# A change to a kernel

A Trainium2 kernel in raw Bass. Each change is traced through the code before it is run; then its result is given, and at the end why.

## The inputs

From the reference program:

~~~python
D_MODEL = 1024
BATCH = 1
SEQ = 1024
DEPTH = 1
HEAD_DIM = 64
N_HEADS_DIL = D_MODEL // (2 * HEAD_DIM)
N_HEADS_NA = D_MODEL // (2 * HEAD_DIM)
WIDTH_DIL = N_HEADS_DIL * HEAD_DIM
WIDTH_NA = N_HEADS_NA * HEAD_DIM
MIX_WIDTH = WIDTH_DIL + WIDTH_NA
DIL_PATTERNS = ((128, 1), (512, 4), (2048, 16))
DIL_BLOCK = 64
GRID_W = 64
NA_WIN_ROWS = 8
NA_WIN_COLS = 16
NA_Q_ROWS = 4
NA_Q_COLS = 16
NA_K_COLS = 32
N_GROUPS = 4
EXPERTS_PER_GROUP = 4
N_EXPERTS = N_GROUPS * EXPERTS_PER_GROUP
TOP_K_EXPERT = 2
D_EXPERT = 256
RMS_EPS = 1e-6
NEG_INF = -1e30
D_MIX = D_MODEL
EPS = 1e-6
GLA_HEADS = 4
GLA_DV_TOTAL = D_MIX // 2
GLA_DK_TOTAL = GLA_DV_TOTAL // 2
GLA_DK = GLA_DK_TOTAL // GLA_HEADS
GLA_DV = GLA_DV_TOTAL // GLA_HEADS
GLA_LOW_RANK = 16
GLA_GATE_NORM = 16.0
GLA_CHUNK = 64
S5_WIDTH = D_MIX // 4
S5_GROUP = 16
S5_GROUPS = S5_WIDTH // S5_GROUP
S5_STATE = 64
S5_DT_MIN = 1e-3
S5_DT_MAX = 1e-1
RG_WIDTH = D_MIX // 4
RG_HEADS = 4
RG_HEAD_DIM = RG_WIDTH // RG_HEADS
def setup_inputs(seed=0):
    out = dict(first_inputs(seed))
    for name, value in second_inputs(seed + 1).items():
        if name != "x":
            out[name + "_2"] = value
    return out
def setup_inputs(seed=0):
    import zlib
    import numpy as np
    out = dict(_drawn_inputs(seed))
    spreads = {}
    factors = {'b_group': 5.342,
     'b_router': 3.451,
     's5_lambda_re_2': 200.0,
     's5_lambda_im_2': 34.92,
     's5_log_dt_2': 30.344,
     's5_c_re_2': 21.416,
     's5_b_re_2': 8.0,
     's5_b_im_2': 8.0,
     's5_c_im_2': 8.0}
    for name, (base, spread) in spreads.items():
        noise = np.random.default_rng([zlib.crc32(name.encode()), seed]).standard_normal(out[name].shape)
        drawn = base * np.exp(spread * noise) if base else spread * noise
        out[name] = __import__('jax').numpy.asarray(drawn.astype(out[name].dtype))
    for name, factor in factors.items():
        out[name] = (out[name] * factor).astype(out[name].dtype)
    return out
~~~

## The kernel

This version passes the check below. Parts that the changes do not touch are left out, as marked.

~~~python
import concourse.bass as bass
from concourse import mybir
from contextlib import ExitStack
import numpy as np
P = 128
S = 1024
D = 1024
NT = D // P
HALF = 512
DH = 64
NH = 16
NEG = -1e30
EPS = 1e-6
SLOTS = 4
# ... lines 15 to 17 left out
N_EXP, N_GRP, EPG = 16, 4, 4
F_EXP = 256
NBLK = 2 * S // P + N_EXP - 1
XPG = 6
XBUF = 3
FF = 22
# ... lines 24 to 29 left out
CH = 64
GLA_STEPS = [("o", 0), ("o", 1), ("sum", 0), ("o", 2), ("root", 0), ("sum", 1), ("o", 3), ("root", 1), ("sum", 2),
             ("root", 2), ("sum", 3), ("root", 3)]
NCH = S // CH
# ... lines 34 to 45 left out
    _at += _n
NCOL = _at
def key_tiles(h, i):
    if h < 8:
        return 0, 8
    return (max(i - 2, 0), min(i + 3, 8)) if 2 <= i <= 5 else ((0, 4) if i < 2 else (4, 8))
def build(nc, xT, params, w_in, w_out, w_moe, w_in2, w_out2, w_up, w_down, dil_strip, na_strip, s5_b, s5_c, out):
    f32, i32, u32 = mybir.dt.float32, mybir.dt.int32, mybir.dt.uint32
# ... lines 54 to 59 stand in the diff
            return ctx.enter_context(nc.sbuf_tensor(name, shape, dt))
        def sem(name):
            return ctx.enter_context(nc.semaphore(name))
        f32r = mybir.dt.float32r
        with ExitStack() as second:
            hTr = [second.enter_context(nc.sbuf_tensor(f"hT_part{t}", [P, S], f32r)) for t in range(NT)]
            Wr = [second.enter_context(nc.sbuf_tensor(f"work_part{t}", [P, S], f32r)) for t in range(37 + RING)]
        hT = sb("hT", [P, NT, S])
        W = sb("work", [P, 37, S])
        ring = sb("ring", [P, RING, NT * P])
        bT = W[:, 29:37, :]
        cst = sb("cst", [P, NCOL])
        small = sb("small", [P, 40, 8])
        s5p = sb("s5p", [P, 26, 8])
        sp4 = sb("sp4", [P, 2])
# ... lines 75 to 81 left out
        PS = [ctx.enter_context(nc.psum_tensor(f"ps{i}", [P, S], f32)) for i in range(SLOTS)]
        BHI = [Wr[29 + t][:, :] for t in range(NT)]
        WHI, WLO = [Wr[25][:, :], Wr[27][:, :]], [Wr[26][:, :], Wr[28][:, :]]
# ... lines 85 to 88 left out
            return cst[:, PCOLS[name] + c:PCOLS[name] + c + n]
        def mat(name, c=0, n=P):
            return cst[:, MCOLS[name] + c:MCOLS[name] + c + n]
        ones, ident = mat("ones"), mat("ident")
        w_loaded = [sem(f"w_loaded{i}") for i in range(RING)]
        mm_done = sem("mm_done")
        x_loaded = [sem(f"x_loaded{i}") for i in range(4)]
        cst_loaded = sem("cst_loaded")
# ... lines 97 to 102 stand in the diff
        block_loaded = [sem(f"block_loaded{i}") for i in range(2)]
        y_stored = [sem(f"y_stored{i}") for i in range(3)]
        y_gathered = [sem(f"y_gathered{i}") for i in range(4)]
        member_ready, rank_read, dispatch_ready, xtm_ready = (
            sem("member_ready"), sem("rank_read"), sem("dispatch_ready"), sem("xtm_ready"))
        xT_ready, up_ready, hT_ready, y_ready, ysum_ready = (
            sem("xT_ready"), sem("up_ready"), sem("hT_ready"), sem("y_ready"), sem("ysum_ready"))
        ysum_added = sem("ysum_added")
        out_stored = sem("out_stored")
        sq_ready, sq_used, std_ready, normed = sem("sq_ready"), sem("sq_used"), sem("std_ready"), sem("normed")
        eps_set = sem("eps_set")
        qk_parts = sem("qk_parts")
        whi_ready, wlo_ready = sem("whi_ready"), sem("wlo_ready")
        xn_ready, xhi_ready, xlo_ready = sem("xn_ready"), sem("xhi_ready"), sem("xlo_ready")
        prod_ready, ffhi_ready = sem("prod_ready"), sem("ffhi_ready")
        qkv_ready, vT_ready = sem("qkv_ready"), sem("vT_ready")
        inverse_ready, root_spread = sem("inverse_ready"), sem("root_spread")
        scores_ready, exp_done, pT_ready, heads_done, f_ready = (
            sem("scores_ready"), sem("exp_done"), sem("pT_ready"), sem("heads_done"), sem("f_ready"))
        h_ready = sem("h_ready")
        gdiff_ready, gexp_done, tdiff_ready, texp_done = (
            sem("gdiff_ready"), sem("gexp_done"), sem("tdiff_ready"), sem("texp_done"))
        silu_ready = sem("silu_ready")
        in2_ready = sem("in2_ready")
        qz_ready, onep_ready, s5v_ready, pool_link, s5c_ready = (sem(n) for n in ("qz_ready", "onep_ready", "s5v_ready", "pool_link", "s5c_ready"))
        conv_ready, gates_ready, tanh_ready, root_ready, ggate_ready, rg_ready = (
            sem("conv_ready"), sem("gates_ready"), sem("tanh_ready"), sem("root_ready"), sem("ggate_ready"), sem("rg_ready"))
        s5b_ready, s5bT_ready, s5x_ready, s5y_ready, s5g_ready, s5s_ready, s5_ready = (
            sem("s5b_ready"), sem("s5bT_ready"), sem("s5x_ready"), sem("s5y_ready"), sem("s5g_ready"), sem("s5s_ready"), sem("s5_ready"))
        s5in_ready, gk_biased, gexps_used, decay_ready, gk_abs, gk_exp, gk_ln, bc_ready, gexps, gprods, klT_ready, state_ready, intra_ready, o_ready, gsilu, gla_ready = (
            sem(n) for n in ("s5in_ready", "gk_biased", "gexps_used", "decay_ready", "gk_abs", "gk_exp", "gk_ln", "bc_ready", "gexps", "gprods", "klT_ready", "state_ready",
                             "intra_ready", "o_ready", "gsilu", "gla_ready"))
        conv0_ready, conv1_ready, gelu_ready, ffact_ready = (
            sem("conv0_ready"), sem("conv1_ready"), sem("gelu_ready"), sem("ffact_ready"))
        dve_link, act_link = sem("dve_link"), sem("act_link")
        scaled_ready = sem("scaled_ready")
# ... lines 139 to 161 left out
        def add_norm(src, gain, dst, scratch, tiles, use, root_use=None, parts=None):
            root_use = use + 1 if root_use is None else root_use
            norms.append(dict(src=src, gain=gain, dst=dst, scratch=scratch, tiles=tiles, use=use, sq0=sq_base[0],
                              index=len(norms), parts=parts, lo0=split_base[0], xn0=xn_base[0], root_use=root_use))
# ... lines 166 to 174 left out
        Wp = [W[:, t, :] for t in range(29)]
# ... lines 176 to 213 left out
        n_att2 = add_norm(Hp, "attn_norm", Bp, Wp[22:25], 8, take(2))
# ... lines 215 to 268 left out
        for m in range(8):
# ... lines 270 to 276 left out
            emptied[P_BU[m]] = emptied[P_BU[m] + 1] = (s5in_ready, m + 1)
# ... lines 278 to 291 left out
            emptied[P_UP[j] + 1] = (prod_ready, j + 1)
        unit_use = U_QKV + U_VT + [P_OUT + m for m in range(8)]
        unit_use += MAIN[0:16] + MAIN[17:19]
        unit_use += [P_OUT2 + m for m in range(8)]
        for what, i in FFN_STEPS:
            unit_use += [P_UP[i], P_UP[i] + 1] if what == "up" else [P_DOWN[i] + m for m in range(8)]
        Mp = Wp[25:29]
        PG_U, PG_RX, PG_RG, PG_Q, PG_K, PG_V, PG_G = 0, 2, 4, 6, 8, 10, 14
# ... lines 300 to 305 stand in the diff
        block = ctx.enter_context(nc.Block())
        ZERO = hT[:, 1, S - P:S]
        RV = {"L": (0, 160), "gd": (160, 32), "oh": (192, 32), "gm": (224, 8), "gw": (232, 8), "v4": (240, 32),
              "o1": (272, 32), "o2": (304, 32), "m1": (336, 8), "m2": (344, 8), "d1": (352, 8), "w1": (360, 8),
              "w2": (368, 8), "t4": (376, 32), "v4b": (408, 32), "c4": (440, 32), "tm": (472, 8), "gs": (480, 8),
              "t5": (488, 32), "nblk": (520, 16), "ends": (536, 16), "start": (552, 16), "fe": (568, NBLK), "fq": (600, NBLK),
              "s1": (640, 128), "s2": (768, 128), "member": (896, 128), "p1": (1024, 8), "p2": (1032, 8),
              "p1i": (1040, 8), "p2i": (1048, 8), "wait_i": (1056, NBLK), "page_i": (1088, NBLK), "ends_i": (1120, 16),
              "tot": (1152, 128), "base": (1280, 144), "cmp": (1424, 16 * NBLK), "ntok": (1936, 16)}
        routing = W[:, 8:10, :].rearrange("p a b -> p (a b)")
# ... lines 316 to 324 left out
        xw = W[:, 13:13 + XBUF * XPG, :].rearrange("p a b -> p (a b)")
        YG = [Wp[13 + i] for i in range(4)]
        @block.sync
        def _(sp):
            def experts():
                for e in range(N_EXP):
# ... lines 331 to 333 left out
                    if e == 1:
                        sp.wait_ge(normed, n_ffn["index"] + 1)
# ... lines 336 to 341 left out
                    sp.dma_start(xw[:, (e % XBUF) * XPG * S:(e % XBUF + 1) * XPG * S], w_moe[e]).then_inc(expert_dma[e % XBUF], 16)
# ... lines 343 to 372 left out
        SB = [hT[:, 4, :], hT[:, 5, :], W[:, 24, :]]
        PT = [hT[:, 6, :], hT[:, 7, :]]
        @block.gpsimd
        def _(pool):
            pool.memset(epsc[:], EPS).then_inc(eps_set, 1)
            pool.memset(zeros[:], 0.0).then_inc(eps_set, 1)
            def split(n):
# ... lines 380 to 387 left out
                pool.tensor_tensor(WLO[n % 2][:, 0:cols], w, WHI_F[n % 2][:, 0:cols], ALU.subtract).then_inc(wlo_ready, 1)
            for n in range(24):
                split(n)
            for h in range(NH):
# ... lines 392 to 403 left out
                pool.tensor_tensor(QS[h % 2][other, :], q[own, :], QS[h % 2][own, :].bitcast(f32), ALU.subtract).then_inc(qk_parts, 1)
                pool.tensor_tensor(KL[h % 2][own, :], k[own, :], KH[h % 2][own, :].bitcast(f32), ALU.subtract).then_inc(qk_parts, 1)
                pool.tensor_tensor(KL[h % 2][other, :], k[own, :], KH[h % 2][own, :].bitcast(f32), ALU.subtract).then_inc(qk_parts, 1)
# ... lines 407 to 440 left out
            pool.wait_ge(mm_done, done(use_y[NBLK - 1]))
            for tt in range(NT):
                for r, name in enumerate(("p1i", "p2i")):
                    k = (2 * tt + r) % 4
                    if tt >= 2:
                        pool.wait_ge(ysum_ready, tt - 1)
                    pool.indirect_dma_start(YG[k], None, y_slots, bass.IndirectOffsetOnAxis(ap=R(name)[:, tt:tt + 1].bitcast(u32), axis=0),
                                            bounds_check=NBLK * P - 1, oob_is_err=True).then_inc(y_gathered[k], 16)
# ... lines 449 to 454 stand in the diff
                ins.then_inc(pool_link, 1)
                pool.wait_ge(pool_link, links[0])
            for j in range(8):
                vr, vi, ec, es = VR[j % 2], VI[j % 2], EC[j % 2], ES[j % 2]
                pool.wait_ge(s5v_ready, j + 1)
                if j >= 1:
                    pool.wait_ge(s5x_ready, j)
                pool.tensor_tensor(QA, vi, es, ALU.mult)
                link(pool.tensor_tensor(QB, vr, es, ALU.mult))
                pool.tensor_tensor(vr, vr, ec, ALU.mult)
# ... lines 465 to 470 stand in the diff
        @block.tensor
        def _(pe):
            def slot(n):
                if n >= SLOTS:
                    pe.wait_ge(*emptied[n - SLOTS])
                return PS[n % SLOTS]
            def unit(u):
                pe.wait_ge(w_loaded[u % RING], 16 * (u // RING + 1))
                return ring[:, u % RING, :]
            def column_tile(u, n, rhs, kt=NT):
                ps, w = slot(n), unit(u)
                for half in range(2):
                    for k in range(kt):
                        mm = pe.matmul(ps[:, half * HALF:(half + 1) * HALF], w[:, k * P:(k + 1) * P],
                                       rhs[k][:, half * HALF:(half + 1) * HALF], start=(k == 0), stop=(k == kt - 1))
                        if half == 1 and k == kt - 1:
                            mm.then_inc(mm_done, 1)
            def first_pair(u, n0, n1, hi, ready, base, lo=None):
                pss = [slot(n0), slot(n1)]
                if lo is None:
                    ws = [(unit(u + i), None) for i in range(2)]
                else:
                    pe.wait_ge(wlo_ready, split_of[u + 1] + 1)
                    ws = [(WHI[split_of[u + i] % 2], WLO[split_of[u + i] % 2]) for i in range(2)]
                last = len(hi) - 1
                for k in range(len(hi)):
                    pe.wait_ge(ready, base + k + 1)
                    w = slice(k * P, (k + 1) * P)
                    for i in range(2):
                        for half in range(2):
                            c = slice(half * HALF, (half + 1) * HALF)
                            mm = pe.matmul(pss[i][:, c], ws[i][0][:, w], hi[k][:, c], start=(k == 0), stop=(lo is None and k == last))
                            if lo is not None:
                                pe.matmul(pss[i][:, c], ws[i][0][:, w], lo[k][:, c], start=False, stop=False)
                                mm = pe.matmul(pss[i][:, c], ws[i][1][:, w], hi[k][:, c], start=False, stop=(k == last))
                        if k == last:
                            mm.then_inc(mm_done, 1)
            def parts_tile(u, n, hi, lo, ready=None, base=0):
# ... lines 509 to 511 left out
                for half in range(2):
                    c = slice(half * HALF, (half + 1) * HALF)
                    for k in range(len(hi)):
                        if ready is not None and half == 0:
# ... lines 516 to 537 left out
            def norm_root(c):
                pe.wait_ge(inverse_ready, c["index"] + 1)
                ps = slot(c["root_use"])
                for half in range(2):
                    mm = pe.matmul(ps[:, half * HALF:(half + 1) * HALF], ones, c["scratch"][2][:, half * HALF:(half + 1) * HALF],
# ... lines 543 to 562 left out
            def scores(u):
# ... lines 564 to 568 left out
                w = n if n <= HALF else n // 2
                for b in range(n // w):
                    c0 = k0 * P + b * w
                    for part in (KH, KL):
                        mm = pe.matmul(ps[:, b * HALF:b * HALF + w], QS[h % 2][:, i * P:(i + 1) * P],
# ... lines 574 to 615 left out
            pe.wait_ge(normed, n_ffn["index"] + 1)
# ... lines 617 to 630 left out
            pe.matmul(ps[:, HALF:HALF + P], ones, R("member"), start=True, stop=True).then_inc(mm_done, 1)
# ... lines 632 to 639 left out
            def block_g(b):
                pages[b] = pe.value_load(R("page_i")[0:1, b:b + 1].bitcast(i32), min_val=0, max_val=2 * XPG * S)
# ... lines 642 to 644 left out
                for k in range(NT):
                    mm = pe.matmul(ps[:, 0:HALF], XT[b % 2][:, k * P:(k + 1) * P], xw[:, bass.ds(pages[b] + k * HALF, HALF)],
# ... lines 647 to 654 left out
            def block_y(b):
                pe.wait_ge(hT_ready, b + 1)
                ps = slot(use_y[b])
                for half in range(2):
                    for f in range(2):
                        mm = pe.matmul(ps[:, half * HALF:(half + 1) * HALF], HAT[b % 2][:, f * P:(f + 1) * P],
                                       xw[:, bass.ds(pages[b] + 4 * S + f * S + half * HALF, HALF)], start=(f == 0), stop=(f == 1))
# ... lines 662 to 673 left out
            norm(n_att2)
            main = [0]
            def project(count=1):
                for _ in range(count):
# ... lines 678 to 683 left out
                    else:
                        ps = slot(MAIN[m])
                        for half in range(2):
                            for k in range(NT):
                                mm = pe.matmul(ps[0:16, half * HALF:(half + 1) * HALF], mat("low", k * 16, 16),
                                               Bp[k][:, half * HALF:(half + 1) * HALF], start=(k == 0), stop=(k == NT - 1))
                        mm.then_inc(mm_done, 1)
            first_pair(U_IN2, MAIN[0], MAIN[1], Bp, xn_ready, n_att2["xn0"])
            main[0] = 2
            project(1)
            for c in range(2):
                pe.wait_ge(conv_ready, c + 1)
                for gate in range(2):
# ... lines 697 to 703 stand in the diff
            for c in range(2):
                ps = slot(P_S5T + c)
                for j in range(8):
                    mm = pe.transpose(ps[:, j * P:(j + 1) * P], Wp[10 + c][:, j * P:(j + 1) * P], ident)
                mm.then_inc(mm_done, 1)
            project(2)
            pe.wait_ge(s5bT_ready, 2)
            for j in range(9):
                if j < 8:
                    pe.wait_ge(in2_ready, 4)
                    for c in range(2):
                        ps = slot(P_BU[j] + c)
                        for half in range(2):
                            mm = pe.matmul(ps[:, half * HALF:(half + 1) * HALF], BT[c][:, j * P:(j + 1) * P],
                                           Wp[PG_U + j // 4][:, half * HALF:(half + 1) * HALF], start=True, stop=True)
# ... lines 719 to 721 left out
                if j >= 1:
                    i = j - 1
                    pe.wait_ge(s5x_ready, i + 1)
# ... lines 725 to 727 left out
                    for half in range(2):
                        for c, x in enumerate((VR[i % 2], VI[i % 2])):
                            mm = pe.matmul(ps[r:r + 32, half * HALF:(half + 1) * HALF], cmat[:, c, i, :],
                                           x[:, half * HALF:(half + 1) * HALF], start=(c == 0), stop=(c == 1))
# ... lines 732 to 734 left out
            for m in range(2):
                ps = slot(P_GLU + m)
                for half in range(2):
                    for k in range(2):
                        mm = pe.matmul(ps[:, half * HALF:(half + 1) * HALF], mat("glu", k * 256 + m * P),
                                       Wp[k][:, half * HALF:(half + 1) * HALF], start=(k == 0), stop=(k == 1))
# ... lines 741 to 745 left out
            for m in range(2):
                ps = slot(P_GK + m)
                for half in range(2):
                    mm = pe.matmul(ps[:, half * HALF:(half + 1) * HALF], cst[0:16, MCOLS["gkup"] + m * P:MCOLS["gkup"] + (m + 1) * P],
                                   Wp[5][0:16, half * HALF:(half + 1) * HALF], start=True, stop=True)
# ... lines 751 to 760 left out
            vv = W[:, PG_V:PG_V + 4, :].rearrange("p a (b c) -> p (a b) c", c=HALF)
            for m in range(2):
                pe.wait_ge(klT_ready, m + 1)
                for q4 in range(4):
                    ps = slot(P_KV + 4 * m + q4)
                    for j in range(4):
                        n = 4 * q4 + j
                        r0, tt = (n % 2) * CH, n // 2
                        c0 = (j % 2) * HALF + (j // 2) * 256
# ... lines 770 to 823 left out
        def _(act):
            links = [0]
            def link(ins):
                links[0] += 1
                ins.then_inc(act_link, 1)
                act.wait_ge(act_link, links[0])
            def norm_squares(c, gate=None):
                for t in range(c["tiles"]):
                    if gate is not None:
                        gate(t)
# ... lines 834 to 836 left out
            def norm_std(c):
                act.wait_ge(sq_used, c["sq0"] + c["tiles"])
                if c["index"] >= 4:
                    act.wait_ge(inverse_ready, c["index"] - 3)
                act.activation(std[:, c["index"] % 4, :], PS[c["use"] % SLOTS][:, 0:NT], ACT.Sqrt, bias=epsc[:],
                               scale=1.0 / (P * c["tiles"])).then_inc(std_ready, 1)
            def norm(c, gate=None):
                norm_squares(c, gate)
# ... lines 845 to 847 left out
                    act.wait_ge(xn_ready, c["xn0"] + t + 1)
                    act.activation(c["parts"][0][t], c["dst"][t], ACT.Copy).then_inc(xhi_ready, 1)
            act.wait_ge(eps_set, 1)
            def x_gate(t):
                if t % 2 == 0:
                    act.wait_ge(x_loaded[t // 2], 16)
            norm(n_mix, x_gate)
            norm_parts(n_mix)
# ... lines 856 to 861 stand in the diff
                    act.activation(Wp[24], PS[U_VT[m - 16] % SLOTS][:, :], ACT.Copy).then_inc(vT_ready, 1)
                n = U_QKV[m] if m < 16 else U_V[m - 16]
                act.wait_ge(mm_done, done(n))
                ps = PS[n % SLOTS]
                if m < 16:
                    dst, src = Wp[m], ps[:, :]
                else:
# ... lines 869 to 874 stand in the diff
                s = SB[u % 3][:, 0:(k1 - k0) * P]
                act.activation(s, s, ACT.Exp, bias=negm[:, u % 4:u % 4 + 1], scale=-1.0,
                               accum_out=den[:, u % 8:u % 8 + 1]).then_inc(exp_done, 1)
            def copy_pT(u):
                k0, k1 = key_tiles(u // NT, u % NT)
                n = use_t[u]
                act.wait_ge(mm_done, done(n))
                if u >= 2:
                    act.wait_ge(mm_done, done(use_o[u - 2]))
                act.activation(PT[u % 2][:, 0:(k1 - k0) * P], PS[n % SLOTS][:, 0:(k1 - k0) * P], ACT.Copy).then_inc(pT_ready, 1)
            def copy_f(i):
                act.wait_ge(mm_done, done(use_f[i]))
                ps = PS[use_f[i] % SLOTS]
                act.activation(W[:, 0:7, i * P:(i + 1) * P], ps[:, 0:7 * P].rearrange("p (k n) -> p k n", n=P), ACT.Copy)
# ... lines 889 to 909 left out
            for tt in range(NT):
                act.wait_ge(mm_done, done(P_XTM + tt))
                act.activation(Wp[tt], PS[(P_XTM + tt) % SLOTS][:, :], ACT.Copy).then_inc(xtm_ready, 1)
            act.wait_ge(x_scattered, 16 * 2 * NT)
            def block_xT(b):
# ... lines 915 to 917 left out
                act.activation(XT[b % 2], PS[use_x[b] % SLOTS][:, :], ACT.Copy).then_inc(xT_ready, 1)
            def block_silu(b):
# ... lines 920 to 922 left out
                act.activation(SG[b % 2], PS[use_g[b] % SLOTS][:, 0:F_EXP], ACT.Silu).then_inc(silu_ready, 1)
# ... lines 924 to 935 left out
            norm(n_att2, fin1_gate)
            act.wait_ge(normed, n_att2["index"] + 1)
            dsts = [Wp[PG_RX], Wp[PG_RX + 1], Wp[PG_U], Wp[PG_U + 1], Wp[PG_RG], Wp[PG_RG + 1], Wp[PG_Q], Wp[PG_Q + 1],
                    Wp[PG_K], Wp[PG_K + 1]] + [Wp[PG_G + j] for j in range(4)]
            vdst = W[:, PG_V:PG_V + 4, :].rearrange("p a (b c) -> p (a b) c", c=HALF)
            main = [0]
            def take_out(count=1):
                for _ in range(count):
                    m = main[0]
                    main[0] += 1
                    act.wait_ge(mm_done, done(MAIN[m]))
                    ps = PS[MAIN[m] % SLOTS]
                    if m < 14:
                        dst, src = dsts[m], ps[:, :]
                    elif m != 16:
                        v = m - 14 - (m > 16)
                        dst, src = vdst[:, :, v * P:(v + 1) * P], ps[:, :].rearrange("p (a b) -> p a b", a=NT)
                    else:
                        act.wait_ge(s5g_ready, 2)
                        dst, src = Wp[5][0:16, :], ps[0:16, :]
                    act.activation(dst, src, ACT.Copy, scale=DH ** -0.5 if m in (6, 7) else 1.0).then_inc(in2_ready, 1)
            take_out(3)
            for c in range(2):
# ... lines 959 to 971 stand in the diff
                act.wait_ge(mm_done, done(P_S5T + c))
                act.activation(BT[c], PS[(P_S5T + c) % SLOTS][:, :], ACT.Copy).then_inc(s5bT_ready, 1)
            take_out(1)
            rg_root(1)
            take_out(1)
# ... lines 977 to 983 stand in the diff
            act.wait_ge(s5x_ready, 8)
            act.wait_ge(mm_done, done(P_CX[7]))
            take_out(2)
            for c in range(2):
                n = P_GLU + c
                act.wait_ge(mm_done, done(n))
                act.activation(Wp[22 - c], PS[n % SLOTS][:, :], ACT.Sigmoid, bias=par("b_glu", c)).then_inc(s5s_ready, 1)
            def rg_gate(t):
                act.wait_ge(rg_ready, 2)
            norm_squares(n_rg, rg_gate)
            take_out(1)
# ... lines 995 to 1000 left out
            link(act.activation(pair(27), pair(27), ACT.Exp, scale=-1.0))
            act.activation(pair(27), pair(27), ACT.Ln, bias=1.0).then_inc(gk_ln, 1)
            act.wait_ge(bc_ready, 1)
            for k in range(4):
# ... lines 1005 to 1009 left out
                if k in (0, 2):
                    take_out(1)
            for m in range(2):
                last = act.activation(decay[:, m, :], Wp[25 + m].rearrange("p (n c) -> p n c", c=CH)[:, :, CH - 1], ACT.Exp)
            last.then_inc(decay_ready, 1)
            for m in range(2):
                n = P_KLT + m
                act.wait_ge(mm_done, done(n))
                act.activation(Wp[21 + m], PS[n % SLOTS][:, :], ACT.Copy).then_inc(klT_ready, 1)
            for h in range(4):
                act.activation(Wp[PG_G + h], Wp[PG_G + h], ACT.Silu).then_inc(gsilu, 1)
            for h in range(5):
                if h < 4:
# ... lines 1023 to 1025 left out
                    act.activation(n_gla[h]["src"][0], PS[P_O[h] % SLOTS][:, :], ACT.Copy).then_inc(o_ready, 1)
# ... lines 1027 to 1034 left out
            for j in range(FF):
# ... lines 1036 to 1039 left out
                act.activation(Wp[22 + j % 3], PS[n % SLOTS][:, :], ACT.Identity, bias=par("ff_cb", j),
                               scale=par("ff_w", 2 * FF + j)).then_inc(conv0_ready, 1)
# ... lines 1042 to 1051 left out
        def _(dve):
            links = [0]
            def link(ins):
                links[0] += 1
                ins.then_inc(dve_link, 1)
                dve.wait_ge(dve_link, links[0])
            def norm_inverse(c):
                r = std[:, c["index"] % 4, :]
                dve.wait_ge(std_ready, c["index"] + 1)
# ... lines 1061 to 1063 left out
            def norm_apply(c):
                r = PS[c["root_use"] % SLOTS][:, :]
                dve.wait_ge(root_spread, c["index"] + 1)
                for t in range(c["tiles"] + (1 if c["parts"] else 0)):
# ... lines 1068 to 1073 left out
                    if c["parts"] and t >= 1:
                        dve.wait_ge(xn_ready, c["xn0"] + t)
                        dve.wait_ge(xhi_ready, c["lo0"] + t)
                        dve.tensor_tensor(c["parts"][1][t - 1], c["dst"][t - 1], c["parts"][0][t - 1].bitcast(f32),
                                          ALU.subtract).then_inc(xlo_ready, 1)
# ... lines 1079 to 1081 left out
                dve.sem_inc(normed, 1)
# ... lines 1083 to 1108 left out
            def exp_parts(x, w):
# ... lines 1110 to 1112 left out
                ts(k, k, MAGIC, None, ALU.subtract)
# ... lines 1114 to 1138 left out
            tt(s5p[:, 0, :], two_k, part, ALU.add)
# ... lines 1140 to 1144 left out
            ts(k, k, MAGIC, None, ALU.subtract)
# ... lines 1146 to 1161 left out
            ts(s5p[:, 1, :], cm1, 1.0, None, ALU.add)
            tt(t1, hs, hc, ALU.mult)
            ts(s5p[:, 2, :], t1, 2.0, None, ALU.mult)
            tt(ere, em1, s5p[:, 1, :], ALU.mult)
            tt(ere, ere, cm1, ALU.add)
            tt(eim, s5p[:, 0, :], s5p[:, 2, :], ALU.mult)
# ... lines 1168 to 1174 left out
            tt(s5p[:, 3, :], fre, l2, ALU.mult)
            tt(fim, eim, lre, ALU.mult)
            tt(t1, ere, lim, ALU.mult)
            tt(fim, fim, t1, ALU.subtract)
            tt(s5p[:, 4, :], fim, l2, ALU.mult)
            ts(s5p[:, 25, :], s5p[:, 4, :], -1.0, None, ALU.mult)
            tt(s5p[:, 5, :], s5p[:, 1, :], s5p[:, 1, :], ALU.bypass) if False else link(dve.tensor_copy(s5p[:, 5, :], s5p[:, 1, :]))
            link(dve.tensor_copy(s5p[:, 6, :], s5p[:, 2, :]))
            for k2 in range(1, 10):
                c0, s0 = s5p[:, 3 + 2 * k2, :], s5p[:, 4 + 2 * k2, :]
                tt(t1, s0, s0, ALU.mult)
                ts(s5p[:, 5 + 2 * k2, :], t1, -2.0, 1.0, ALU.mult, ALU.add)
                tt(t1, c0, s0, ALU.mult)
                ts(s5p[:, 6 + 2 * k2, :], t1, 2.0, None, ALU.mult)
# ... lines 1189 to 1197 left out
            link(dve.reciprocal(z2, z2))
            tt(z, z, z2, ALU.mult)
            tt(z2, z, z, ALU.mult)
            lg = tmp()[:, 0:2]
            ts(lg, z2, 2.0 / 17, 2.0 / 15, ALU.mult, ALU.add)
            for q in (13, 11, 9, 7, 5, 3, 1):
                tt(lg, lg, z2, ALU.mult)
                ts(lg, lg, 2.0 / q, None, ALU.add)
# ... lines 1206 to 1211 stand in the diff
                nk = (k1 - k0) * P
                n = use_s[u]
                if i == 0:
                    dve.wait_ge(strip_loaded[h % 2], 16 * (h // 2 + 1))
                dve.wait_ge(mm_done, done(n))
                if u >= 3:
                    dve.wait_ge(mm_done, done(use_t[u - 3]))
# ... lines 1219 to 1225 left out
                w = nk if nk <= HALF else nk // 2
                def banks(ap):
                    return ap if w == nk else ap.rearrange("p (b w) -> p b w", w=w)
                scores = PS[n % SLOTS][:, 0:nk] if w == nk else PS[n % SLOTS][:, :].rearrange("p (b w) -> p b w", w=HALF)[:, :, 0:w]
                dve.tensor_tensor_reduce(out=banks(SB[u % 3][:, 0:nk]), in0=scores, in1=banks(bias), scale=-1.0,
                                         scalar=3.0e38, op0=ALU.add, op1=ALU.min,
                                         accum_out=negm[:, u % 4:u % 4 + 1]).then_inc(scores_ready, 1)
            def head_out(u):
# ... lines 1234 to 1238 left out
                dve.tensor_scalar(Bp[i][:, h * DH:(h + 1) * DH], PS[use_o[u] % SLOTS][:, 0:DH], rd, None, ALU.mult).then_inc(heads_done, 1)
# ... lines 1240 to 1248 left out
            def add_to_h(n0, base):
                for m in range(8):
                    dve.wait_ge(mm_done, done(n0 + m))
                    dve.tensor_tensor(Hp[m], PS[(n0 + m) % SLOTS][:, :], Hp[m], ALU.add).then_inc(h_ready, 1)
# ... lines 1253 to 1261 left out
            link(dve.tensor_tensor(v3("L", 20), PS[P_ROUTE % SLOTS][:, 0:160].rearrange("p (t n) -> p t n", n=20),
# ... lines 1263 to 1265 left out
            dve.tensor_tensor(v3("gd", 4), g4, bc("gm", 4), ALU.subtract).then_inc(gdiff_ready, 1)
# ... lines 1267 to 1282 left out
            dve.tensor_tensor(R("d1"), R("m2"), R("m1"), ALU.subtract).then_inc(tdiff_ready, 1)
            for g in range(N_GRP):
                sel = v3("oh", 4)[:, :, g:g + 1].to_broadcast([P, NT, 4])
                dve.tensor_tensor(v3("s1", 16)[:, :, 4 * g:4 * g + 4], v3("o1", 4), sel, ALU.mult)
                last = dve.tensor_tensor(v3("s2", 16)[:, :, 4 * g:4 * g + 4], v3("o2", 4), sel, ALU.mult)
            link(last)
# ... lines 1289 to 1299 left out
            rank = PS[P_RANK % SLOTS][:, 0:P].rearrange("p (t e) -> p t e", e=16)
            link(dve.tensor_copy(R("tot"), PS[P_RANK % SLOTS][:, HALF:HALF + P]))
# ... lines 1302 to 1308 left out
            ts(R("nblk"), R("nblk"), MAGIC, None, ALU.subtract)
            link(dve.tensor_tensor_scan(R("ends"), ones[:, 0:16], R("nblk"), 0.0, ALU.mult, ALU.add))
            tt_(R("start"), R("ends"), R("nblk"), ALU.subtract)
# ... lines 1312 to 1327 left out
            ts(R("fq"), R("fq"), MAGIC, None, ALU.subtract)
            stt(R("fq"), R("fq"), -float(XBUF), R("fe"), ALU.mult, ALU.add)
            ts(R("fq"), R("fq"), float(XPG * S), None, ALU.mult)
# ... lines 1331 to 1335 left out
            def block_up(b):
# ... lines 1337 to 1339 left out
                dve.tensor_tensor(HA[b % 2], PS[use_g[b] % SLOTS][:, F_EXP:2 * F_EXP], SG[b % 2], ALU.mult).then_inc(up_ready, 1)
            def block_hT(b):
# ... lines 1342 to 1344 left out
                dve.tensor_copy(HAT[b % 2], PS[use_h[b] % SLOTS][:, 0:F_EXP]).then_inc(hT_ready, 1)
            def block_y(b):
# ... lines 1347 to 1350 left out
                dve.tensor_copy(YB[b % 3], PS[use_y[b] % SLOTS][:, :]).then_inc(y_ready, 1)
# ... lines 1352 to 1355 left out
            for tt in range(NT):
# ... lines 1357 to 1365 left out
                dve.tensor_tensor(cols, PS[(P_YSUM + tt) % SLOTS][:, :].rearrange("p (k n) -> p k n", n=P), cols,
                                  ALU.add).then_inc(ysum_ready, 1)
            norm(n_fin1)
            norm(n_att2)
            dve.wait_ge(s5_loaded, 32)
            bm, br = [Wp[10], Wp[11]], [Wp[12], Wp[13]]
            for j in range(8):
                cols = slice(j * P, (j + 1) * P)
                dve.tensor_scalar(br[0][:, cols], bm[0][:, cols], s5p[:, 4, j:j + 1], None, ALU.mult)
                last = dve.tensor_scalar(br[1][:, cols], bm[1][:, cols], s5p[:, 25, j:j + 1], None, ALU.mult)
            link(last)
            for j in range(8):
                cols = slice(j * P, (j + 1) * P)
                fr = s5p[:, 3, j:j + 1]
                dve.scalar_tensor_tensor(out=bm[0][:, cols], in0=bm[0][:, cols], scalar=fr, in1=br[1][:, cols],
                                         op0=ALU.mult, op1=ALU.add)
                last = dve.scalar_tensor_tensor(out=bm[1][:, cols], in0=bm[1][:, cols], scalar=fr, in1=br[0][:, cols],
                                                op0=ALU.mult, op1=ALU.add)
# ... lines 1384 to 1390 stand in the diff
                    ins = dve.scalar_tensor_tensor(out=y[:, s_:S], in0=x[:, 0:S - s_], scalar=par("rg_w", 2 * (3 - s_) + c),
                                                   in1=y[:, s_:S], op0=ALU.mult, op1=ALU.add)
                    if s_ < 3:
                        link(ins)
                    else:
# ... lines 1396 to 1402 stand in the diff
                link(dve.reciprocal(rc, rc))
                link(dve.tensor_tensor(ix, ix, xc, ALU.mult))
                link(dve.tensor_scalar(xc, rc, 2.0, -1.0, ALU.mult, ALU.add))
                dve.wait_ge(root_ready, c + 1)
                link(dve.tensor_tensor(rc, rc, th, ALU.mult))
                link(dve.tensor_tensor(ix, ix, rc, ALU.mult))
                link(dve.tensor_tensor_scan(Wp[PG_RX + c], xc, ix, 0.0, ALU.mult, ALU.add))
            dve.wait_ge(in2_ready, 4)
            def rg_out():
                for c in range(2):
                    dve.wait_ge(ggate_ready, c + 1)
                    dve.tensor_tensor(Wp[PG_RX + c], Wp[PG_RX + c], Wp[PG_RG + c], ALU.mult).then_inc(rg_ready, 1)
                dve.wait_ge(rg_ready, 2)
                for c in range(2):
                    last = dve.tensor_scalar(YS[c], Wp[PG_U + c], par("s5_d", c), None, ALU.mult)
                link(last)
            def s5_out(j):
                r = slice(32 * (j % 4), 32 * (j % 4) + 32)
                dve.wait_ge(mm_done, done(P_CX[j]))
                dve.tensor_tensor(YS[j // 4][r, :], PS[P_CX[j] % SLOTS][r, :], YS[j // 4][r, :], ALU.add).then_inc(s5y_ready, 1)
# ... lines 1423 to 1441 stand in the diff
                bre, bim = PS[P_BU[j] % SLOTS][:, :], PS[(P_BU[j] + 1) % SLOTS][:, :]
                dve.tensor_tensor(vr, bre, ec, ALU.mult)
                dve.tensor_tensor(TA, bim, es, ALU.mult)
                dve.tensor_tensor(vi, bim, ec, ALU.mult)
                dve.tensor_tensor(TB, bre, es, ALU.mult).then_inc(s5in_ready, 1)
                dve.wait_ge(s5in_ready, j + 1)
                dve.tensor_tensor(vr, vr, TA, ALU.add)
                link(dve.tensor_tensor(vi, vi, TB, ALU.subtract))
                dve.tensor_tensor_scan(vr, rr.to_broadcast([P, S]), vr, 0.0, ALU.mult, ALU.add)
                dve.tensor_tensor_scan(vi, rr.to_broadcast([P, S]), vi, 0.0, ALU.mult, ALU.add).then_inc(s5v_ready, 1)
# ... lines 1452 to 1464 left out
            for m in range(2):
                n = P_GK + m
                dve.wait_ge(mm_done, done(n))
                x = PS[n % SLOTS][:, :]
# ... lines 1469 to 1476 left out
            for m in range(2):
                last = dve.tensor_tensor_scan(Wp[25 + m], Wp[4], Wp[25 + m], 0.0, ALU.mult, ALU.add)
            link(last)
# ... lines 1480 to 1485 left out
            dve.tensor_tensor(chunks(ex), b3, mid, ALU.subtract).then_inc(bc_ready, 1)
            dve.wait_ge(gexps, 1)
            link(dve.tensor_tensor(pair(4), q, ex, ALU.mult))
            dve.tensor_tensor(chunks(ex), mid, b3, ALU.subtract).then_inc(gexps_used, 1)
            dve.wait_ge(gexps, 2)
            link(dve.tensor_tensor(pair(19), k, ex, ALU.mult))
            dve.tensor_tensor(chunks(ex), end, b3, ALU.subtract).then_inc(gexps_used, 1)
# ... lines 1493 to 1499 left out
            for m in range(2):
                for q4 in range(4):
                    n_ = P_KV + 4 * m + q4
                    dve.wait_ge(mm_done, done(n_))
                    for j in range(4):
# ... lines 1505 to 1507 left out
                        for hh in range(2):
                            r = slice(hh * DH, (hh + 1) * DH)
                            c0 = (j % 2) * HALF + (j // 2) * 256 + hh * P
                            kv = PS[n_ % SLOTS][r, c0:c0 + P]
                            if n == 0:
                                last = dve.tensor_copy(st[m][r, 1, :], kv)
                            else:
                                last = dve.scalar_tensor_tensor(out=st[m][r, n + 1, :], in0=st[m][r, n, :],
                                                                scalar=decay[r, m, n:n + 1], in1=kv,
                                                                op0=ALU.mult, op1=ALU.add)
                        if j < 3 and n < NCH - 2:
                            link(last)
                    last.then_inc(state_ready, 1)
                    dve.wait_ge(state_ready, 4 * m + q4 + 1)
            causal = mat("causal").bitcast(i32)
            for h in range(4):
# ... lines 1524 to 1528 left out
                for tt_ in range(NT):
                    cols = slice(tt_ * P, (tt_ + 1) * P)
                    last = dve.copy_predicated(Mp[h][:, cols], causal, PS[n % SLOTS][:, cols])
                last.then_inc(intra_ready, 1)
# ... lines 1533 to 1539 left out
            for what, i in FFN_STEPS:
# ... lines 1541 to 1544 left out
                y, x = Wp[22 + j % 3], PS[n % SLOTS]
                dve.wait_ge(conv0_ready, j + 1)
                link(dve.scalar_tensor_tensor(out=y[:, 1:S], in0=x[:, 0:S - 1], scalar=par("ff_w", FF + j), in1=y[:, 1:S],
                                              op0=ALU.mult, op1=ALU.add))
                dve.scalar_tensor_tensor(out=y[:, 2:S], in0=x[:, 0:S - 2], scalar=par("ff_w", j), in1=y[:, 2:S],
# ... lines 1550 to 1552 left out
                dve.tensor_tensor(y, PS[(n + 1) % SLOTS][:, :], y, ALU.mult).then_inc(prod_ready, 1)
                dve.wait_ge(prod_ready, j + 1)
                dve.wait_ge(ffhi_ready, j + 1)
                dve.tensor_tensor(FLO[j % FF_KEEP], y, FHI_F[j % FF_KEEP], ALU.subtract).then_inc(ffact_ready, 1)
# ... lines 1557 to 1579 left out
def pack(i):
# ... lines 1581 to 1634 left out
    gate, up = (np.asarray(i[n][0]).reshape(N_EXP, NT, P, F_EXP) for n in ("w_gate", "w_up"))
    gu = np.concatenate([gate, up], 3).transpose(0, 2, 1, 3).reshape(N_EXP, P, 4 * S)
    dn = np.asarray(i["w_down"][0]).reshape(N_EXP, 2, P, D).transpose(0, 2, 1, 3).reshape(N_EXP, P, 2 * S)
# ... lines 1638 to 1649 left out
    return {
        "xT": np.ascontiguousarray(x.T.reshape(NT, P, S).transpose(1, 0, 2)),
# ... lines 1652 to 1656 left out
def kernel(**inputs):
# ... lines 1658 to 1661 left out
    args = [nc.dram_tensor(k, a.shape, mybir.dt.from_np(a.dtype), kind="ExternalInput").ap() for k, a in arrays.items()]
    args.append(nc.dram_tensor("outT", (P, NT, S), mybir.dt.float32, kind="ExternalOutput").ap())
# ... lines 1664 to 1666 left out
    return np.ascontiguousarray(got.transpose(1, 0, 2).reshape(D, S).T).reshape(1, S, D)
~~~

## The check

Each version is built for the chip and then run in the instruction-level simulator with its race detector on. The run must end, and the outputs must be finite and agree with the reference within bounds. A version can fail by a data race, a semaphore race, a deadlock, NaN or inf, wrong values, a read of memory that it has not written, or a refusal by the build. The simulator fills memory that was never written with NaN and refuses most reads of bytes that still belong to an earlier tile.

## Change 1, to the kernel above

~~~diff
--- before.py
+++ after.py
@@ -54,6 +54,7 @@
     ALU, ACT, AX = mybir.AluOpType, mybir.ActivationFunctionType, mybir.AxisListType
     x_slots = nc.dram_tensor("x_slots", (NBLK * P, D), f32, kind="Internal").ap()
     y_slots = nc.dram_tensor("y_slots", (NBLK * P, D), f32, kind="Internal").ap()
+    s5_turns = nc.dram_tensor("s5_turns", (8, P, 2, S), f32, kind="Internal").ap()
     ctx = ExitStack()
     with ctx:
         def sb(name, shape, dt=f32):
@@ -97,6 +98,8 @@
         strip_loaded = [sem(f"strip_loaded{i}") for i in range(2)]
         x_again = sem("x_again")
         s5_loaded = sem("s5_loaded")
+        turns_ready, turns_stored = sem("turns_ready"), sem("turns_stored")
+        turns_loaded = [sem(f"turns_loaded{i}") for i in range(2)]
         zero_set, slots_zeroed, x_scattered = sem("zero_set"), sem("slots_zeroed"), sem("x_scattered")
         expert_dma = [sem(f"expert_dma{i}") for i in range(XBUF)]
         expert_loaded, blocks_done = sem("expert_loaded"), sem("blocks_done")
@@ -300,6 +303,8 @@
         def pair(p0):
             return W[:, p0:p0 + 2, :]
         EC, ES, TA, TB = [Wp[19], Wp[21]], [Wp[20], Wp[22]], Wp[23], Wp[24]
+        TURNS = [W[:, 16 + 2 * i:18 + 2 * i, :] for i in range(4)]
+        RGC, RGT = [Wp[14], Wp[15]], [Wp[16], Wp[17]]
         VR, VI, QA, QB = [Wp[25], Wp[10]], [Wp[26], Wp[11]], Wp[12], Wp[13]
         BT, YS = [Wp[27], Wp[28]], [Wp[4], Wp[5]]
         cmat = Wp[18][:, 0:512].rearrange("p (c j n) -> p c j n", c=2, j=8)
@@ -449,6 +454,12 @@
             pool.wait_ge(ysum_ready, NT)
             pool.dma_start(W[:, 10:12, :], s5_b).then_inc(s5_loaded, 16)
             pool.dma_start(Wp[18][:, 0:512], s5_c).then_inc(s5_loaded, 16)
+            def load_turns(j):
+                pool.dma_start(W[:, 19 + 2 * (j % 2):21 + 2 * (j % 2), :], s5_turns[j]).then_inc(turns_loaded[j % 2], 16)
+            pool.wait_ge(turns_stored, 16 * 8)
+            pool.wait_ge(normed, n_att2["index"] + 1)
+            load_turns(0)
+            load_turns(1)
             links = [0]
             def link(ins):
                 links[0] += 1
@@ -465,6 +476,10 @@
                 link(pool.tensor_tensor(vi, vi, ec, ALU.mult))
                 pool.tensor_tensor(vr, vr, QA, ALU.subtract)
                 pool.tensor_tensor(vi, vi, QB, ALU.add).then_inc(s5x_ready, 1)
+                if j < 6:
+                    pool.wait_ge(s5x_ready, j + 1)
+                    pool.wait_ge(s5in_ready, j + 1)
+                    load_turns(j + 2)
             pool.wait_ge(mm_done, done(P_O[3]))
             for n in range(32, len(split_units)):
                 split(n)
@@ -697,7 +712,7 @@
                     ps = slot(P_RG[2 * c + gate])
                     for half in range(2):
                         mm = pe.matmul(ps[:, half * HALF:(half + 1) * HALF], mat("rg", (2 * gate + c) * P),
-                                       Wp[19 + c][:, half * HALF:(half + 1) * HALF], start=True, stop=True)
+                                       RGC[c][:, half * HALF:(half + 1) * HALF], start=True, stop=True)
                     mm.then_inc(mm_done, 1)
             project(1)
             pe.wait_ge(s5b_ready, 1)
@@ -856,6 +871,8 @@
             act.wait_ge(normed, 1)
             for m in range(24):
                 if m >= 16:
+                    if m == 16:
+                        act.wait_ge(turns_stored, 16 * 8)
                     if m > 16:
                         act.wait_ge(mm_done, done(U_V[m - 17]))
                     act.wait_ge(mm_done, done(U_VT[m - 16]))
@@ -869,6 +886,9 @@
                     dst = W[:, 16:24, (m - 16) * P:(m - 15) * P]
                     src = ps[:, :].rearrange("p (a b) -> p a b", a=NT)
                 act.activation(dst, src, ACT.Copy, scale=DH ** -0.5 if m < 8 else 1.0).then_inc(qkv_ready, 1)
+                if 6 <= m < 14:
+                    act.wait_ge(turns_ready, m - 5)
+                    act.dma_start(s5_turns[m - 6], TURNS[(m - 6) % 4]).then_inc(turns_stored, 16)
             def expo(u):
                 k0, k1 = key_tiles(u // NT, u % NT)
                 act.wait_ge(scores_ready, u + 1)
@@ -959,13 +979,13 @@
                 for gate in range(2):
                     n = P_RG[2 * c + gate]
                     act.wait_ge(mm_done, done(n))
-                    act.activation(Wp[(23 if gate else 21) + c], PS[n % SLOTS][:, :], ACT.Sigmoid,
+                    act.activation(Wp[23 + c] if gate else RGT[c], PS[n % SLOTS][:, :], ACT.Sigmoid,
                                    bias=par("rg_bx" if gate else "rg_ba", c)).then_inc(gates_ready, 1)
                 act.wait_ge(gates_ready, 2 * c + 2)
-                act.activation(Wp[21 + c], Wp[21 + c], ACT.Tanh, scale=sp4[:, c:c + 1]).then_inc(tanh_ready, 1)
+                act.activation(RGT[c], RGT[c], ACT.Tanh, scale=sp4[:, c:c + 1]).then_inc(tanh_ready, 1)
             def rg_root(c):
                 act.wait_ge(onep_ready, c + 1)
-                act.activation(Wp[21 + c], Wp[21 + c], ACT.Sqrt, scale=4.0).then_inc(root_ready, 1)
+                act.activation(RGT[c], RGT[c], ACT.Sqrt, scale=4.0).then_inc(root_ready, 1)
             rg_root(0)
             take_out(1)
             for c in range(2):
@@ -977,7 +997,9 @@
             act.wait_ge(in2_ready, 6)
             for c in range(2):
                 act.activation(Wp[PG_RG + c], Wp[PG_RG + c], ACT.Gelu_apprx_tanh).then_inc(ggate_ready, 1)
-            take_out(8)
+            take_out(4)
+            act.wait_ge(rg_ready, 2)
+            take_out(4)
             act.wait_ge(s5y_ready, 8)
             for c in range(2):
                 act.activation(Wp[c], YS[c], ACT.Gelu_apprx_tanh).then_inc(s5g_ready, 1)
@@ -1206,6 +1228,26 @@
             tt(lg, lg, z, ALU.mult)
             tt(lg, lg, mx_, ALU.add)
             ts(sp4[:], lg, 4.0, None, ALU.mult)
+            for j in range(8):
+                ec, es = TURNS[j % 4][:, 0, :], TURNS[j % 4][:, 1, :]
+                ta, tb = Wp[24][:, 0:HALF], Wp[24][:, HALF:S]
+                if j >= 4:
+                    dve.wait_ge(turns_stored, 16 * (j - 3))
+                dve.memset(ec[:, 0:1], 1.0)
+                link(dve.memset(es[:, 0:1], 0.0))
+                for k2 in range(10):
+                    n = 1 << k2
+                    wc, ws = s5p[:, 5 + 2 * k2, j:j + 1], s5p[:, 6 + 2 * k2, j:j + 1]
+                    dve.tensor_scalar(ta[:, 0:n], es[:, 0:n], ws, None, ALU.mult)
+                    link(dve.tensor_scalar(tb[:, 0:n], ec[:, 0:n], ws, None, ALU.mult))
+                    dve.scalar_tensor_tensor(out=ec[:, n:2 * n], in0=ec[:, 0:n], scalar=wc, in1=ta[:, 0:n],
+                                             op0=ALU.mult, op1=ALU.subtract)
+                    last = dve.scalar_tensor_tensor(out=es[:, n:2 * n], in0=es[:, 0:n], scalar=wc, in1=tb[:, 0:n],
+                                                    op0=ALU.mult, op1=ALU.add)
+                    if k2 < 9:
+                        link(last)
+                last.then_inc(turns_ready, 1)
+                dve.wait_ge(turns_ready, j + 1)
             def biased(u):
                 h, i = u // NT, u % NT
                 k0, k1 = key_tiles(h, i)
@@ -1384,7 +1426,7 @@
             last.then_inc(s5b_ready, 1)
             dve.tensor_scalar(Wp[18][:, 256:512], Wp[18][:, 256:512], -1.0, None, ALU.mult).then_inc(s5c_ready, 1)
             for c in range(2):
-                x, y = Wp[PG_RX + c], Wp[19 + c]
+                x, y = Wp[PG_RX + c], RGC[c]
                 dve.wait_ge(in2_ready, c + 1)
                 link(dve.tensor_scalar(y, x, par("rg_w", 6 + c), par("rg_cb", c), ALU.mult, ALU.add))
                 for s_ in range(1, 4):
@@ -1396,7 +1438,7 @@
                         ins.then_inc(conv_ready, 1)
             dve.wait_ge(conv_ready, 2)
             for c in range(2):
-                xc, th, ix, rc = Wp[19 + c], Wp[21 + c], Wp[23 + c], Wp[25 + c]
+                xc, th, ix, rc = RGC[c], RGT[c], Wp[23 + c], Wp[25 + c]
                 dve.wait_ge(tanh_ready, c + 1)
                 dve.tensor_scalar(rc, th, 1.0, None, ALU.add).then_inc(onep_ready, 1)
                 dve.wait_ge(onep_ready, c + 1)
@@ -1423,19 +1465,7 @@
             for j in range(8):
                 rr = s5p[:, 0, j:j + 1]
                 ec, es, vr, vi = EC[j % 2], ES[j % 2], VR[j % 2], VI[j % 2]
-                if j >= 2:
-                    dve.wait_ge(s5x_ready, j - 1)
-                dve.memset(ec[:, 0:1], 1.0)
-                link(dve.memset(es[:, 0:1], 0.0))
-                for k2 in range(10):
-                    n = 1 << k2
-                    wc, ws = s5p[:, 5 + 2 * k2, j:j + 1], s5p[:, 6 + 2 * k2, j:j + 1]
-                    dve.tensor_scalar(TA[:, 0:n], es[:, 0:n], ws, None, ALU.mult)
-                    link(dve.tensor_scalar(TB[:, 0:n], ec[:, 0:n], ws, None, ALU.mult))
-                    dve.scalar_tensor_tensor(out=ec[:, n:2 * n], in0=ec[:, 0:n], scalar=wc, in1=TA[:, 0:n],
-                                             op0=ALU.mult, op1=ALU.subtract)
-                    link(dve.scalar_tensor_tensor(out=es[:, n:2 * n], in0=es[:, 0:n], scalar=wc, in1=TB[:, 0:n],
-                                                  op0=ALU.mult, op1=ALU.add))
+                dve.wait_ge(turns_loaded[j % 2], 16 * (j // 2 + 1))
                 dve.wait_ge(mm_done, done(P_BU[j] + 1))
                 if j >= 2:
                     dve.wait_ge(mm_done, done(P_CX[j - 2]))
~~~

### Trace

1. The hunks in order.
   - DRAM `s5_turns` (8, P, 2, S) is added.
   - Semaphores `turns_ready`, `turns_stored` and `turns_loaded[0..1]` are added.
   - `TURNS` is four slots, tiles 16-17, 18-19, 20-21, 22-23. `RGC` is tiles 14, 15 and `RGT` is tiles 16, 17.
   - Pool gains `load_turns`, a wait for `turns_stored` at 128 and for `normed`, loads 0 and 1, and in-loop loads j+2.
   - The PE gate matmul reads `RGC[c]`.
   - ACT waits `turns_stored` at m == 16, and issues stores at m = 6..13.
   - ACT sigmoid, tanh and root move to `RGT`.
   - `take_out(8)` becomes 4, a wait on `rg_ready` 2, then 4.
   - DVE builds eight tables before attention in `TURNS[j % 4]`, with temporaries in tile 24.
   - The DVE convolution and recurrence use `RGC`/`RGT`. The table build in the S5 loop is replaced by a wait on `turns_loaded`.

2. `s5_turns[j]` is [128, 2, 1024], and `TURNS[i] = W[:, 16 + 2 * i:18 + 2 * i, :]` has the same shape and fp32 type. The load destination `W[:, 19 + 2 * (j % 2):21 + 2 * (j % 2), :]` is tiles 19-20 for even j and 21-22 for odd j. `EC, ES = [Wp[19], Wp[21]], [Wp[20], Wp[22]]`, so cosine and sine land under the right names. No cast is involved, so ACT and Pool may both issue these DMAs. Shapes close.

3. Early table contents. For k2 = 0, n = 1: ta[0:1], tb[0:1], then ec[1:2], es[1:2]. For k2 = 9, n = 512: `ta` is `Wp[24][:, 0:HALF]`, exactly 512 wide, and ec[512:1024] is written. Every column of both tiles is written. The two products are independent, and the `link` on the second follows the first in the same DVE queue. At k2 = 9 the last write increments `turns_ready`, and `dve.wait_ge(turns_ready, j + 1)` holds DVE before the next table reuses `ta`. Values match the deleted loop, and `s5p` is filled earlier on DVE.

4. Do QKV writes hit tables in progress? ACT for m = 0..15 writes `Wp[m]`, tiles 0 to 15. Tile 24 and tiles 16..23 are first written at m = 16, behind `act.wait_ge(turns_stored, 16 * 8)`. A count of 128 needs all eight stores in full, and store 7 needs `turns_ready` 8, after the last use of tile 24. That wait is sound. The scratch of `n_mix` is in left-out lines, so its overlap with 16..24 cannot be tested.

5. Can the early phase deadlock? ACT m = 6 waits `turns_ready` 1, which DVE reaches without ACT stores. DVE j = 4 waits `turns_stored` 16, after store 0 at m = 6. DVE j = 7 waits 64, after stores 0..3, at m = 6..9. ACT m = 10 waits `turns_ready` 5, which needs only 16. No cycle appears.

6. Which increments can meet the DVE waits? The writer is `act.dma_start(s5_turns[m - 6], TURNS[(m - 6) % 4]).then_inc(turns_stored, 16)`.
   - DVE completes tables 0, 1, 2, 3 without waiting for any store, giving `turns_ready` = 4.
   - ACT issues store 0 after m = 6, store 1 after m = 7, store 2 after m = 8 and store 3 after m = 9.
   - Between these lines ACT waits on `turns_ready`, `mm_done` and its own copies' inputs. Nothing printed waits for store 0 before store 1 is issued.
   - So up to four stores can be in flight on one semaphore.

7. DVE at j = 4 runs `dve.wait_ge(turns_stored, 16 * (j - 3))`, a wait for 16, then writes `ec[:, 0:1]` in `TURNS[0]`, the source of store 0. Is 16 proof that store 0 is finished? The Trainium skill's DMA page says completion is not FIFO per issuing engine, and that each SDMA engine adds its own +1. It warns directly that two DMAs in flight sharing one semaphore can satisfy a wait early. For example, 12 engines done with store 0 and 4 of those done with store 1 also make 16, while four engines of store 0 still read tiles 16-17. At j = 5 the wait for 32 can be filled by parts of stores 0 to 3, and j = 6 and j = 7 are alike. The one intended increment is not the only one able to meet the wait. This suspicion stands.

8. Does another wait order it? Store 4 depends on `turns_ready` 5 and hence follows DVE's j = 4, but stores 1, 2 and 3 depend on no DVE wait for store 0. Other streams here have a semaphore per slot: `w_loaded[u % RING]`, `expert_dma[e % XBUF]`, `y_gathered[k]`. The new loads follow that form with `turns_loaded[j % 2]`; the stores do not.

9. Later loads. Pool waits `turns_stored` 128 and `normed` past `n_att2`, whose scratch is tiles 22..24. Then loads 0 and 1 fill 19..22, and the gate path now keeps to 14..17, 23, 24 and 25, 26. Load j + 2 follows `s5x_ready` j + 1 (Pool's reads of ec, es done) and `s5in_ready` j + 1 (DVE's reads done). Per slot, load 4 is issued only after DVE j = 2 passed its wait for 32, so `turns_loaded[0]` at 32 has one meaning. The last trip, j = 5, loads 7 and waits reach 64. This part closes.

10. Gate tiles. `PG_G` is 14, so m = 10..13 write tiles 14..17, now also `RGC`/`RGT`. The takes before are 3 + 1 + 1 + 1 = 6, so `take_out(4)` covers m = 6..9 (tiles 6..9) and the wait on `rg_ready` 2 precedes m = 10. `rg_ready` 2 follows both scans, which read `RGC`. PE's reads of `RGC` precede the gate activations. Memory order closes. Where `rg_out()` is called is in left-out lines, so a cycle through PE's slots is not fully excluded, though none is shown. `br` in 12, 13 and `cmat` in 18 do not overlap the moved tiles.

11. The first certain fault is in the table build before attention: stores in flight share `turns_stored`, and DVE takes partial counts of it. The ambiguity is in the program on every schedule, although actual damage to the bytes depends on timing. The unordered reuse of `TURNS[0]` is its consequence in memory. The forecast is that the detector reports the semaphore wait at 16, with a data race on tiles 16-17 as the other way of naming the same fault.

Verdict before the run: it fails with a semaphore race (chance of passing: 17 in 100).

### Result

The version failed with a semaphore race.

~~~text
SemaphoreRace: DVE (I-17469) waits for semaphore $115 turns_stored >= 16, which can be met by Activation (I-15274) (incremented it to 16) and also by Activation (I-15278) (incremented it to 32): on hardware the wait may pass after either.
~~~

## Trying a fix

Step 7 found this fault: the wait for 16 on `turns_stored` is DVE's at j = 4, and the Activation instructions reaching 16 and 32 are stores 0 and 1. A repair needs one semaphore per `TURNS` slot; the whole-stream waits for 128 must follow it.

~~~diff
--- before.py
+++ after.py
@@ -99,5 +99,6 @@
         x_again = sem("x_again")
         s5_loaded = sem("s5_loaded")
-        turns_ready, turns_stored = sem("turns_ready"), sem("turns_stored")
+        turns_ready = sem("turns_ready")
+        turns_stored = [sem(f"turns_stored{i}") for i in range(4)]
         turns_loaded = [sem(f"turns_loaded{i}") for i in range(2)]
         zero_set, slots_zeroed, x_scattered = sem("zero_set"), sem("slots_zeroed"), sem("x_scattered")
@@ -457,5 +458,6 @@
             def load_turns(j):
                 pool.dma_start(W[:, 19 + 2 * (j % 2):21 + 2 * (j % 2), :], s5_turns[j]).then_inc(turns_loaded[j % 2], 16)
-            pool.wait_ge(turns_stored, 16 * 8)
+            for stored in turns_stored:
+                pool.wait_ge(stored, 16 * 2)
             pool.wait_ge(normed, n_att2["index"] + 1)
             load_turns(0)
@@ -873,5 +875,6 @@
                 if m >= 16:
                     if m == 16:
-                        act.wait_ge(turns_stored, 16 * 8)
+                        for stored in turns_stored:
+                            act.wait_ge(stored, 16 * 2)
                     if m > 16:
                         act.wait_ge(mm_done, done(U_V[m - 17]))
@@ -889,5 +892,5 @@
                 if 6 <= m < 14:
                     act.wait_ge(turns_ready, m - 5)
-                    act.dma_start(s5_turns[m - 6], TURNS[(m - 6) % 4]).then_inc(turns_stored, 16)
+                    act.dma_start(s5_turns[m - 6], TURNS[(m - 6) % 4]).then_inc(turns_stored[(m - 6) % 4], 16)
             def expo(u):
                 k0, k1 = key_tiles(u // NT, u % NT)
@@ -1233,5 +1236,5 @@
                 ta, tb = Wp[24][:, 0:HALF], Wp[24][:, HALF:S]
                 if j >= 4:
-                    dve.wait_ge(turns_stored, 16 * (j - 3))
+                    dve.wait_ge(turns_stored[j % 4], 16)
                 dve.memset(ec[:, 0:1], 1.0)
                 link(dve.memset(es[:, 0:1], 0.0))
~~~

Each slot has two stores. The second follows `turns_ready` j + 1, hence DVE's wait for 16 on that slot, so only the first can meet it. Four waits for 32 cover all eight stores for ACT and Pool. Three more semaphores are needed, a small addition. The larger risk is a hidden fault in the later phase: the `rg_ready` wait between the two `take_out(4)` calls depends on left-out lines. A pass is the likelier end. Chance of passing: 82 in 100.

The patched version passed the check.

The run confirms that one semaphore per `TURNS` slot clears the reported race, and no second fault showed; the patched version was not run on a chip. The patch cures the fault: each of DVE's waits for 16 now counts one store alone. It gives up no overlap and no part of the change, at a cost of three semaphores. The hunks were tested only together. The loads already had `turns_loaded[j % 2]`. One semaphore per slot is not the only repair, as the try's "needs" suggests: a single wait for 64 on the shared semaphore at j = 4, in place of the four waits, would count stores 0 to 3 in full, because store 4 follows it, but DVE would then wait for all four stores before table 4 (not run).

## Why change 1 failed

The message says that the wait may pass after either store, and the Trainium skill's DMA page says why: the engines of one DMA finish independently, so a wait on a semaphore that two DMAs in flight share can pass before the first has fully landed. Before the change no table was stored: DVE built each table in the S5 loop, and `s5x_ready` guarded its reuse.

A chip could be harmed: DVE may overwrite `TURNS[0]` while some engines still read it for store 0, leaving a wrong table in `s5_turns` (not run).

The trace in hindsight. The forecast was right. Steps 6 and 7 decided it, and they hold for the wait at 16. Step 6's bound of four holds only up to that wait, and step 7's "alike" does not fit j = 7: 64 is all of stores 0 to 3, so parts of these four alone cannot fill it. Stores 4, 5 and 6, which follow only DVE's earlier waits, are what make the wait for 64 ambiguous. Recounted: DVE's waits were 16, 32, 48, 64; 8 stores make 128, now 32 on each of four semaphores. Step 4 left the scratch of `n_mix` open and step 10 left the place of `rg_out()` open, both on left-out lines. The patched version keeps those lines and the moved tiles, so its pass settles both doubts for the check. Step 11's data race on tiles 16-17 was not reported; it is the consequence in memory of the same wait, and the per-slot semaphores remove it.

To carry over. When a change adds several DMAs that increment one semaphore, count how many can be in flight at each wait; a wait meant for an earlier DMA does not prove that it finished if a later DMA, whose increments the wait does not count, is ordered neither after that wait nor after the increments that it counts.
